# A change to a kernel

A Trainium2 kernel in raw Bass. Each change is traced through the code before it is run; then its result is given, and at the end why.

## The inputs

From the reference program:

~~~python
D_MODEL = 1024
BATCH = 1
SEQ = 512
DEPTH = 1
CONV_WIDTH = D_MODEL
CONV_KERNEL = 31
N_RET_HEADS = 8
RET_QK_DIM = D_MODEL // N_RET_HEADS
RET_V_DIM = 2 * RET_QK_DIM
RET_QK_WIDTH = N_RET_HEADS * RET_QK_DIM
RET_V_WIDTH = N_RET_HEADS * RET_V_DIM
RET_CHUNK = 128
ROPE_BASE = 10000.0
D_FF = 2816
FFN_CONV_KERNEL = 3
LN_EPS = 1e-5
DEEPNORM_ALPHA = (2.0 * DEPTH) ** 0.25
DEEPNORM_BETA = (8.0 * DEPTH) ** -0.25
N_MOD = 6
IN_SIZES = (RET_QK_WIDTH, RET_QK_WIDTH, RET_V_WIDTH, RET_V_WIDTH,
            CONV_WIDTH, CONV_WIDTH, D_MODEL, D_MODEL)
IN_WIDTH = sum(IN_SIZES)
IN_SPLITS = tuple(int(s) for s in np.cumsum(IN_SIZES)[:-1])
_first_inputs = first_inputs
_narrow_inputs = first_inputs
GRID_W = 64
CTX_LEN = 256
D_MIX = D_MODEL
HG_WIDTH = D_MIX // 2
HG_HEAD_DIM = 128
HG_HEADS = HG_WIDTH // HG_HEAD_DIM
ML_WIDTH = D_MIX - HG_WIDTH
ML_HEADS = 4
ML_V_DIM = ML_WIDTH // ML_HEADS
ML_QK_DIM = ML_V_DIM // 2
ML_QK_WIDTH = ML_HEADS * ML_QK_DIM
CONV_K = 3
def setup_inputs(seed=0):
    out = dict(first_inputs(seed))
    for name, value in second_inputs(seed + 1).items():
        if name != "x":
            out[name + "_2"] = value
    for name, value in third_inputs(seed + 2).items():
        if name != "x":
            out[name + "_3"] = value
    return out
def setup_inputs(seed=0):
    import zlib
    import numpy as np
    out = dict(_drawn_inputs(seed))
    spreads = {}
    factors = {'norm1_w_2': 3.003,
     'ml_conv_w_2': 7.916,
     'ml_conv_b_2': 115.197,
     'ml_norm_w_2': 5.507,
     'meta_tokens_3': 4.549,
     'attn_norm_g_3': 8.0,
     'mla_q_norm_g_3': 8.0,
     'w_uq_3': 3.714,
     'mla_kv_norm_g_3': 8.0,
     'ffn_norm_g_3': 8.0,
     'final_norm_g_3': 27.053}
    for name, (base, spread) in spreads.items():
        noise = np.random.default_rng([zlib.crc32(name.encode()), seed]).standard_normal(out[name].shape)
        drawn = base * np.exp(spread * noise) if base else spread * noise
        out[name] = jnp.asarray(drawn.astype(out[name].dtype))
    for name, factor in factors.items():
        out[name] = (out[name] * factor).astype(out[name].dtype)
    return out
~~~

## The kernel

This version passes the check below. Parts that the changes do not touch are left out, as marked.

~~~python
from contextlib import ExitStack
import numpy as np
import concourse.bass as bass
from concourse import mybir
F32 = mybir.dt.float32
F32R = mybir.dt.float32r
U8 = mybir.dt.uint8
I32 = mybir.dt.int32
ALU = mybir.AluOpType
ACT = mybir.ActivationFunctionType
AX = mybir.AxisListType
P = 128
# ... lines 13 to 48 left out
        self.sem, self.base = handle, 0
# ... lines 50 to 61 left out
class Core:
    def __init__(self, nc, ctx, ap):
# ... lines 64 to 87 left out
        self.sq = sb("sq", [P, 3, 512])
        self.rstd = sb("rstd", [P, 512])
        at = nc.sbuf_base
# ... lines 91 to 93 left out
        self.bank = [ctx.enter_context(nc.psum_tensor(f"bank{i}", [P, 512], F32)) for i in range(8)]
# ... lines 95 to 113 left out
        self.more = [sig(f"more{i}") for i in range(13)]
# ... lines 115 to 123 left out
        at = VEC_AT[name]
# ... lines 125 to 128 left out
        if (at, size) not in self.rounded:
# ... lines 130 to 143 left out
        at = m % PARTED * PIECE
        return self.highs[:, at:at + self.pieces[self.dense_at[m]][1]]
    def low(self, m):
        at = m % PARTED * PIECE
# ... lines 148 to 165 left out
    def make_high(self, act, m):
# ... lines 167 to 172 left out
        act.activation(self.high(m), self.raw(n), ACT.Copy).then_inc(self.high_made.sem, 1)
# ... lines 174 to 195 left out
        total, at = len(tiles) * len(cuts), 0
# ... lines 197 to 278 left out
class Dense(Pass):
    def __init__(self, k, name, src, chunks, per=1, act=None, dve=None, counts=None, ready=None, first=None):
        self.k, self.src, self.chunks, self.per = k, src, chunks, per
        self.tiles = k.plan[name]
        self.act_evict, self.dve_evict, self.counts, self.ready = act, dve, counts or {}, ready
# ... lines 284 to 318 left out
    def tensor_step(self, pe, i):
        k, cols = self.k, self.cols
        for n in range(self.per * i, self.per * (i + 1)):
# ... lines 322 to 325 left out
            for m, a, b in self.tiles[n]:
                pe.wait_ge(k.low_made.sem, m + 1)
                high, low = k.high(m), k.low(m)
                for c in range(len(self.chunks)):
                    out = self.bank(n, c)
                    for kk in range(a, b):
                        if n == 0 and c == 0 and self.ready:
                            self.ready(pe, kk - start)
# ... lines 334 to 360 left out
    def __init__(self, k, name, src, rows, act, row=None, **rest):
# ... lines 362 to 418 left out
class Norm(Pass):
    def __init__(self, k, src, whole, nt, n, mean, eps, center, gain=None, post=None, shift=None, parts=None,
                 after=None):
        self.k, self.src, self.whole, self.nt, self.n, self.center = k, src, whole, nt, n, center
        self.gain, self.post, self.shift, self.parts, self.after = gain, post, shift, parts, after
# ... lines 424 to 454 left out
    def squares(self, act):
        k = self.k
        for j in range(self.nt):
            if self.center:
                act.wait_ge(*k.dve_done(j + 1))
            elif self.after:
# ... lines 461 to 527 left out
    def ready(self, eng, j):
        if self.parts:
            eng.wait_ge(*self.k.parted(j + 1 - self.nt))
        elif self.shifts:
# ... lines 532 to 534 left out
class Halves(Pass):
    def __init__(self, k, src, parts, nt):
        self.k, self.src, self.parts, self.nt = k, src, parts, nt
        self.counts = {k.act_done: nt, k.parted: nt}
    def scalar(self, act):
        for j in range(self.nt):
            act.activation(self.parts(j)[0], self.src(j), ACT.Copy).then_inc(self.k.act_done.sem, 1)
# ... lines 542 to 566 left out
class Start(Pass):
# ... lines 568 to 582 left out
        for n, at in enumerate(B1_ROW):
            sp.dma_start(k.arena[0:1, at:at + 1024], ap["b_v"][:, 1024 * n:1024 * (n + 1)]).then_inc(k.loaded.sem, 16)
        sp.dma_start(k.arena[:, B1_QK:B1_QK + 2048].bitcast(I32), ap["masks"]).then_inc(k.masks_in.sem, 16)
    def scalar(self, act):
# ... lines 587 to 591 left out
        act.activation(k.ones_r[:, :], k.mean[0:1, 3, :], ACT.Copy).then_inc(k.constants.sem, 1)
# ... lines 593 to 635 left out
def conv_input(k, src, ready):
# ... lines 637 to 649 left out
    return Dense(k, "w_cpair", src, LAT_ONLY, 2, act_evict, dve_evict, None, ready, first=zeros)
# ... lines 651 to 670 left out
def to_tiles(k, name, src, chunks, func, dst, bias=None, ready=None):
    def act_evict(act, i, d):
        d.done(act, i)
        for c in range(len(chunks)):
            act.activation(dst(i, c), d.bank(i, c), func, **({"bias": k.v(bias, i)} if bias else {})
                           ).then_inc(*d.free(i, c))
    return Dense(k, name, src, chunks, 1, act_evict, ready=ready)
class RowParts(Pass):
    def __init__(self, k, staged):
        self.k, self.staged, self.counts = k, staged, {k.act_done: 2}
    def scalar(self, act):
        k = self.k
        self.staged.evicted(act, 2 * (DT - 1))
        for n, at in enumerate(B1_ROW):
            act.activation(k.stage_r[0:1, 1024 * n:1024 * (n + 1)], k.arena[0:1, at:at + 1024], ACT.Copy
# ... lines 686 to 688 left out
        for n, at in enumerate(B1_ROW):
# ... lines 690 to 692 left out
def conv_out(k, parts, ready):
# ... lines 694 to 696 left out
    return Dense(k, "w_conv_out", lambda kk, c: parts(kk), LAT_ONLY, 1, None, dve_evict, None, ready)
def head_values(k, h):
    return k.a(B1_V + 1024 * h, 4, 256)
def values(k, parts):
    def act_evict(act, i, d):
        d.done(act, i)
        dst = k.arena[:, B1_V + 2048 * i:B1_V + 2048 * (i + 1)].rearrange("p (h t e) -> p h t e", h=2, t=4)
        for t in range(4):
            act.activation(dst[:, :, t, :], d.bank(i, t).rearrange("p (h e) -> p h e", e=256), ACT.Copy
                           ).then_inc(*d.free(i, t))
    def row(i):
        at = B1_ROW[i // 2]
# ... lines 709 to 753 left out
def stage_retention(k):
# ... lines 755 to 760 left out
    at = [0, 512, 896, 1152]
    scale = float(P ** -0.5)
    rotated, scored, summed, mean_in, variance_in = k.more[0:5]
    roped, weighted, centred, normed, inverted = k.more[5:10]
    copied, squared, tabled = k.more[10:13]
    B = k.bank
    where = [(2, 0), (3, 0), (4, 0), (3, 384)]
    with k.nc.Block() as block:
# ... lines 769 to 776 left out
        def _(pe):
# ... lines 778 to 782 left out
            for h in range(RET_HEADS + 1):
                if h < RET_HEADS:
# ... lines 785 to 787 left out
                    for j in range(4):
                        bank, col = where[j]
                        pe.matmul(B[bank][:, col:col + 512 - j * P], qk[:, 2 * h + 1, j * P:(j + 1) * P],
                                  qk[:, 2 * h, j * P:], start=True, stop=True).then_inc(scored.sem, 1)
# ... lines 792 to 800 left out
                if h < RET_HEADS:
# ... lines 802 to 806 left out
                    mm.then_inc(summed.sem, 1)
# ... lines 808 to 814 left out
        def _(act):
            for h in range(RET_HEADS + 1):
# ... lines 817 to 823 left out
                if h < RET_HEADS:
                    act.wait_ge(*summed(h + 1))
                    for e in range(2):
                        act.activation(qk[:, 2 * h + e, :], B[6 + e][:, :], ACT.Copy).then_inc(copied.sem, 1)
# ... lines 828 to 835 left out
        def _(dve):
# ... lines 837 to 849 left out
            for h in range(RET_HEADS + 1):
                if h < RET_HEADS:
                    if h:
                        dve.wait_ge(*summed(h))
                    dve.wait_ge(*tabled(16 * (h + 1)))
                    for j in range(4):
                        bank, col = where[j]
                        dve.wait_ge(*scored(4 * h + (j + 1 if j != 1 else 4)))
# ... lines 858 to 879 left out
    for s, m in ((k.act_done, n), (rotated, n), (scored, 4 * n), (summed, n), (mean_in, n), (variance_in, n),
# ... lines 881 to 907 left out
def retention_gate(k, src):
    r, low, high = k.a(B1_QK, 16, 512), k.r(B1_QK, 16, 512), k.r(B1_V, 16, 512)
    gates = k.stage[:, :, :, :].rearrange("p a b c -> p (a b) c")
    def highs(act, i):
        act.wait_ge(*k.dve_done(i + 1))
        act.activation(high[:, i, :], r[:, i, :], ACT.Copy).then_inc(k.act_done.sem, 1)
# ... lines 914 to 933 left out
def retention_out(k):
# ... lines 935 to 937 left out
    def act_evict(act, i, d):
        act.wait_ge(*k.dve_done(i + 1))
        act.activation(high[:, i, :], k.X[:, i, :], ACT.Copy).then_inc(k.act_done.sem, 1)
# ... lines 941 to 954 left out
def residual(k, name, src, chunks, gate, alpha=1.0, ready=None, reloaded=False, x=None):
# ... lines 956 to 958 left out
    def act_evict(act, i, d):
        if i == 0:
            if reloaded:
                act.wait_ge(*k.loaded(0))
            for n in range(DT):
                act.activation(tile(n, 0), tile(n, 0), ACT.Copy, scale=alpha).then_inc(k.act_done.sem, 1)
# ... lines 965 to 971 left out
    return Dense(k, name, src, chunks, 1, act_evict if alpha != 1.0 else None, dve_evict,
                 {k.act_done: DT} if alpha != 1.0 else None, ready)
# ... lines 974 to 980 left out
def conv_up(k, src, parts, ready):
# ... lines 982 to 985 left out
    def act_evict(act, i, d):
# ... lines 987 to 995 left out
        act.activation(parts(i)[0], y[:, i % 2, 0, :512], ACT.Copy).then_inc(k.act_done.sem, 1)
# ... lines 997 to 1015 left out
    return Dense(k, "w_up", src, LAT_ONLY, 2, act_evict, dve_evict,
                 {k.act_done: 4 * FT, k.dve_done: 3 * FT, k.parted: FT}, ready)
def swiglu(k, name, src, chunks, parts, n, ready):
    widths = [b - a for a, b in chunks]
    at = [sum(widths[:c]) for c in range(len(chunks))]
# ... lines 1021 to 1026 left out
    def act_evict(act, i, d):
# ... lines 1028 to 1034 left out
        act.activation(parts(i)[0], whole(i)[:, :total], ACT.Copy).then_inc(k.act_done.sem, 1)
# ... lines 1036 to 1045 left out
    return Dense(k, name, src, chunks, 2, act_evict, dve_evict, {k.act_done: n, k.parted: n}, ready)
# ... lines 1047 to 1056 left out
def block_one(k):
# ... lines 1058 to 1078 left out
    padded = conv_input(k, h_src, first.ready)
# ... lines 1080 to 1083 left out
              RowParts(k, padded)]
    conv_norm = Norm(k, lambda j: conv_tile(k, j), lambda j: conv_tile(k, j), DT, SEQ, 0, LN_EPS, True,
                     lambda j: k.v("cln_g", j), ACT.Silu, lambda j: k.v("cln_b", j), conv_parts, conv_done)
    passes += [conv_norm, conv_out(k, conv_parts, conv_norm.ready), values(k, h)]
    run(k, passes)
    stage_rope_tables(k)
    stage_retention(k)
    gated, mixed_in = retention_gate(k, h_src), retention_out(k)
    mixed = residual(k, "w_out", h_src, LAT_ONLY, lambda n, c: k.mod1[:, 16 + n:17 + n], ALPHA,
                     parted_before(k, DT), True)
    ln1 = Norm(k, lambda j: k.X[:, j, :], lambda j: k.X[:, j, :], DT, SEQ, 0, LN_EPS, True, lambda j: k.v("ln1_g", j),
               None, lambda j: k.v("ln1_b", j), None, mixed.evicted)
    centred = k.a(B1_HIDDEN, DT, SEQ)
    second = Norm(k, lambda j: k.X[:, j, :], lambda j: centred[:, j, :], DT, SEQ, 0, LN_EPS, True,
                  lambda j: k.gain[:, 1, j:j + 1], None, lambda j: k.mod1[:, 24 + j:25 + j], h, ln1.ready)
    hidden = terms(k, B1_HIDDEN, B1_HIDDEN + FT * SEQ, FT, SEQ)
    up = conv_up(k, h_src, hidden, second.ready)
    down = residual(k, "w_down", lambda kk, c: hidden(kk), LAT_ONLY, lambda n, c: k.mod1[:, 40 + n:41 + n], ALPHA,
                    parted_before(k, FT))
    ln2 = Norm(k, lambda j: k.X[:, j, :], lambda j: k.X[:, j, :], DT, SEQ, 0, LN_EPS, True, lambda j: k.v("ln2_g", j),
               None, lambda j: k.v("ln2_b", j), None, down.evicted)
    return [Vectors(k), gated, LaterGains(k), mixed_in, Reload(k), mixed, ln1, second, up, down, LoadContext(k), ln2]
HEADS2 = 4
CH = 2 * 64
NCH = TOK // CH
B2_HIGH = A_S
B2_LOW = B2_HIGH + DT * TOK
B2_WHOLE = B2_LOW + DT * TOK
B2_WHOLE_CTX = B2_WHOLE + DT * SEQ
B2_HIDDEN = B2_WHOLE
B2_OUT = B2_WHOLE
B2_QG = B2_OUT + 512
B2_F = B2_QG + 8 * 512
B2_V = B2_F + 8 * TOK
B2_WORK = B2_V + 2 * NCH * 512
ML_QP = B2_OUT + 5 * 512
ML_KC = ML_QP + 4 * 660
ML_Q = ML_KC + 2 * 258
ML_K = ML_Q + 2 * 512
ML_O = ML_K + 2 * TOK
ML_RAW = B2_V
ML_OUT = B2_WORK
B3_HIGH = A_S
B3_LOW = B3_HIGH + DT * (META + SEQ)
LAST_HIDDEN = A_S + 8192
BOTH = [(0, CTX), (CTX, TOK)]
class SecondGains(Pass):
    def __init__(self, k):
        self.k, self.counts = k, {k.gained: 2}
    def vector(self, dve):
        k = self.k
        dve.wait_ge(k.mod_done.sem, len(k.mod_at))
        m = k.mod2[:, :, :].rearrange("p t w -> p (t w)")
        dve.tensor_tensor(m, m, k.v("b_mod", 0, 144), ALU.add).then_inc(k.gained.sem, 1)
        dve.wait_ge(*k.gained(1))
        for at, w in ((0, 0), (1, 1), (2, 0), (3, 1), (4, 0)):
            dve.scalar_tensor_tensor(k.gain[:, at, :], k.mod2[:, 24 * (at // 2) + 8:24 * (at // 2) + 16, w], 1.0,
                                     k.v(f"norm{at // 2 + 1}", 0, 8), ALU.add, ALU.mult)
        for at, m, w in ((5, 16, 1), (6, 16, 0), (7, 64, 0)):
            ins = dve.tensor_scalar(k.gain[:, at, :], k.mod2[:, m:m + 8, w], 0.5, None, ALU.mult)
        ins.then_inc(k.gained.sem, 1)
        dve.wait_ge(*k.gained(2))
def values_two(k, src):
    val = k.arena[:, B2_V:B2_V + 2 * NCH * 512].rearrange("p (s t e) -> p s t e", s=2, t=NCH)
    def act_evict(act, i, d):
        d.done(act, i)
        for t in range(NCH):
            act.activation(val[:, i, t, :], d.bank(i, t), ACT.Copy).then_inc(*d.free(i, t))
    return TokenDense(k, "w_v2", src, [P] * NCH, act_evict)
def stage_hgrn(k):
    qg = k.a(B2_QG, 8, 512)
    fpre = k.a(B2_F, 8, TOK)
    val = k.arena[:, B2_V:B2_V + 2 * NCH * 512].rearrange("p (s t e) -> p s t e", s=2, t=NCH)
    out = k.a(B2_OUT, 4, 512)
    pres = [k.arena[:, A_XC + n * TOK:A_XC + (n + 1) * TOK] for n in range(2)]
    keys = [k.arena[:, B2_WORK + n * TOK:B2_WORK + (n + 1) * TOK] for n in range(2)]
    suf = k.arena[:, B2_WORK + 2 * TOK:B2_WORK + 3 * TOK]
    both = [k.arena[:, A_XC + 2 * TOK:A_XC + 2 * TOK + 512], k.arena[:, B2_WORK + 3 * TOK:B2_WORK + 3 * TOK + 512]]
    decayed = k.rstd
    score = k.sq
# ... lines 1164 to 1170 stand in the diff
    levels = 7
    with k.nc.Block() as block:
        @block.vector
        def _(dve):
            for d in range(2):
                dve.memset(score[:, d, :], 0.0)
            dve.tensor_tensor(k.v("lb1", 0, 8), k.v("lb0", 0, 8), k.v("lb1", 0, 8), ALU.subtract
                              ).then_inc(k.dve_done.sem, 1)
            dve.wait_ge(*k.act_done(1))
            dve.tensor_scalar(k.v("lb1", 0, 8), k.v("lb0", 0, 8), -1.0, 1.0, ALU.mult, ALU.add)
        @block.scalar
        def _(act):
            act.wait_ge(*k.dve_done(1))
            act.activation(k.v("lb0", 0, 8), k.v("lb1", 0, 8), ACT.Sigmoid).then_inc(k.act_done.sem, 1)
    k.dve_done.counted(1)
    k.act_done.counted(1)
    links = []
    with k.nc.Block() as block:
        @block.scalar
        def _(act):
            def gates(n):
# ... lines 1192 to 1203 stand in the diff
        @block.tensor
# ... lines 1205 to 1211 stand in the diff
                    t = slice((c - 2) * CH, (c - 1) * CH)
                    pe.matmul(B[4][:, t], val[:, 0, c, h * P:(h + 1) * P], score[:, d, t], start=True, stop=False)
                    mm = pe.matmul(B[4][:, t], state[:, i, :], decayed[:, t], start=False, stop=True)
                mm.then_inc(summed.sem, 1)
            for n, (h, d) in enumerate(units):
# ... lines 1217 to 1224 stand in the diff
                        qx = qg[:, h, t] if lev == 0 else both[lev % 2][:, t]
                        mm = pe.matmul(B[lev % 4][:, t], kx, qx, start=True, stop=True)
                    mm.then_inc(scored.sem, 1)
                    if n and lev == 1:
                        sums(n - 1)
                pe.wait_ge(*ready(9 * n + 9))
                if n:
                    pe.wait_ge(*taken(n))
                for c in range(NCH):
                    mm = pe.transpose(B[4 + c // 4][:, (c % 4) * P:(c % 4 + 1) * P], key[:, c * CH:(c + 1) * CH],
                                      k.ident[:, :])
                mm.then_inc(turned.sem, 1)
                pe.wait_ge(*turn_copied(n + 1))
                for c in range(NCH):
                    mm = pe.matmul(B[6 + c // 4][:, (c % 4) * P:(c % 4 + 1) * P], key_t[:, c, :],
                                   val[:, 0, c, h * P:(h + 1) * P], start=True, stop=True)
                mm.then_inc(kv_done.sem, 1)
            sums(len(units) - 1)
        @block.vector
        def _(dve):
            d_ = k.dve_done
            def link(ins):
                links.append(1)
                ins.then_inc(d_.sem, 1)
                dve.wait_ge(*d_(len(links)))
            def merge(n, lev):
                h, d = units[n]
                dve.wait_ge(*scored(8 * n + lev + 1))
                dve.copy_predicated(score[:, d, :].rearrange("p (c t) -> p c t", t=CH),
                                    k.masks[:, 8 * d + lev:8 * d + lev + 1, :].to_broadcast([P, 4, CH]),
                                    B[lev % 4][:, :].rearrange("p (c t) -> p c t", t=CH)).then_inc(merged.sem, 1)
# ... lines 1256 to 1262 stand in the diff
                    kv = B[6 + c // 4][:, (c % 4) * P:(c % 4 + 1) * P]
                    at = c * CH + (CH - 1 if d == 0 else 0)
                    if i == 1:
                        link(dve.tensor_copy(state[:, i, :], kv))
                    else:
                        link(dve.scalar_tensor_tensor(state[:, i, :], state[:, i - 1, :], pre[:, at:at + 1], kv,
                                                      ALU.mult, ALU.add))
                dve.sem_inc(states.sem, 1)
            def take(n):
                h, d = units[n]
                dve.wait_ge(*summed(n + 1))
                if d == 0:
                    link(dve.tensor_scalar(out[:, h, :], B[4][:, :], float(P ** -0.5), None, ALU.mult))
                else:
                    link(dve.scalar_tensor_tensor(out[:, h, :], B[4][:, :], float(P ** -0.5), out[:, h, :],
                                                  ALU.mult, ALU.add))
                dve.sem_inc(taken.sem, 1)
            for n, (h, d) in enumerate(units):
                pre, key = pres[n % 2], keys[n % 2]
                one = k.v("lb1", 4 * d + h)
                dve.wait_ge(*gated(n + 1))
                dve.tensor_scalar(pre, pre, one, k.v("lb0", 4 * d + h), ALU.mult, ALU.add)
                dve.memset(suf, 1.0)
                link(dve.tensor_scalar(key, key, one, None, ALU.mult))
                dve.sem_inc(ready.sem, 1)
                qh, kh = 1 - d, d
                for lev in range(1, levels + 1):
                    m = 1 << (lev - 1)
                    edge = m - 1 if d == 0 else 0
                    def halves(ap):
                        return ap.rearrange("p (b s m) -> p b s m", s=2, m=m)
                    x = halves(both[lev % 2])
                    q4, p4, s4, k4 = halves(qg[:, h, :]), halves(pre), halves(suf), halves(key)
                    nctx = CTX // (2 * m)
                    if lev > 2:
                        dve.wait_ge(*scored(8 * n + lev - 1))
                    elif n:
                        dve.wait_ge(*scored(8 * n))
                    nb = TOK // (2 * m)
                    at = len(links)
                    links.extend([1, 1, 1])
                    dve.tensor_tensor(x[:, :, kh, :], k4[:, nctx:, kh, :], s4[:, nctx:, kh, :], ALU.mult
                                      ).then_inc(d_.sem, 1)
                    dve.tensor_tensor(x[:, :, qh, :], q4[:, :, qh, :], p4[:, nctx:, qh, :], ALU.mult
                                      ).then_inc(ready.sem, 1)
                    dve.wait_ge(*d_(at + 1))
# ... lines 1309 to 1315 stand in the diff
                    dve.tensor_tensor(p4[:, :, qh, :], p4[:, :, qh, :],
                                      p4[:, :, kh, edge:edge + 1].to_broadcast([P, nb, m]), ALU.mult
                                      ).then_inc(d_.sem, 1)
                    dve.wait_ge(*d_(at + 3))
                    if lev == 1:
                        if n:
                            carry(n - 1)
                        merge(n, 0)
                    if n and lev == 3:
                        take(n - 1)
                dve.tensor_tensor(decayed[:, :], qg[:, h, :], pre[:, CTX:], ALU.mult)
                link(dve.tensor_tensor(key, key, suf, ALU.mult))
                dve.sem_inc(ready.sem, 1)
# ... lines 1329 to 1335 stand in the diff
    run(k, [Norm(k, lambda j, h=h: out[:, h, :], lambda j, h=h: out[:, h, :], 1, 512, 2, RMS_EPS, False,
                 lambda j, h=h: k.v(weight, h)) for h in range(HEADS2)])
    with k.nc.Block() as block:
        @block.vector
        def _(dve):
            for h in range(HEADS2):
                dve.tensor_tensor(out[:, h, :], out[:, h, :], gates[:, h, :], ALU.mult)
def grid(ap):
    return ap.rearrange("p (r c) -> p r c", c=64)
class Zeros(Pass):
    def __init__(self, k):
        self.k, self.counts = k, {k.dve_done: 1}
    def vector(self, dve):
        dve.memset(self.k.arena[:, ML_QP:ML_Q], 0.0).then_inc(self.k.dve_done.sem, 1)
def memory_inputs(k, lat_src, src):
    pads = k.arena[:, ML_QP:ML_QP + 4 * 660].rearrange("p (t r c) -> p t r c", t=4, c=66)
    kctx = k.a(ML_KC, 2, 258)
    mq, mk = k.a(ML_Q, 2, 512), k.a(ML_K, 2, TOK)
    osig = k.a(ML_O, 4, 512)
    raw = k.a(ML_RAW, 4, TOK)
    def queries(act, i, d):
        act.wait_ge(*k.dve_done(0))
        d.done(act, i)
        act.activation(pads[:, i, 1:9, 1:65], grid(d.bank(i)), ACT.Copy).then_inc(*d.free(i))
    def keys(act, i, d):
        d.done(act, i)
        act.activation(kctx[:, i, 1:257], d.bank(i, 0), ACT.Copy).then_inc(*d.free(i, 0))
        act.activation(pads[:, 2 + i, 1:9, 1:65], grid(d.bank(i, 1)), ACT.Copy).then_inc(*d.free(i, 1))
    def outputs(act, i, d):
        d.done(act, i)
        act.activation(osig[:, i, :], d.bank(i), ACT.Sigmoid).then_inc(*d.free(i))
    def conv(dve):
        outs = [grid(mq[:, 0, :]), grid(mq[:, 1, :]), grid(mk[:, 0, CTX:]), grid(mk[:, 1, CTX:])]
        d = k.dve_done
        for t in range(2):
            of_queries.evicted(dve, t)
            for c in range(2):
                of_keys.evicted(dve, t, c)
        for tap in range(9):
            dy, dx = divmod(tap, 3)
            for t in range(4):
                x = pads[:, t, dy:dy + 8, dx:dx + 64]
                if tap:
                    dve.wait_ge(*d(4 * (tap - 1) + t + 1))
                    dve.scalar_tensor_tensor(outs[t], x, k.v("mconv_w", 9 * t + tap), outs[t], ALU.mult, ALU.add
                                             ).then_inc(d.sem, 1)
                else:
                    dve.tensor_scalar(outs[t], x, k.v("mconv_w", 9 * t), k.v("mconv_b", t), ALU.mult, ALU.add
                                      ).then_inc(d.sem, 1)
        for dx in range(3):
            for t in range(2):
                y, x, w = mk[:, t, :CTX], kctx[:, t, dx:dx + CTX], k.v("mconv_w", 9 * (2 + t) + 3 + dx)
                if dx:
                    dve.wait_ge(*d(36 + 2 * (dx - 1) + t + 1))
                    dve.scalar_tensor_tensor(y, x, w, y, ALU.mult, ALU.add).then_inc(d.sem, 1)
                else:
                    dve.tensor_scalar(y, x, w, k.v("mconv_b", 2 + t), ALU.mult, ALU.add).then_inc(d.sem, 1)
    def gates(act, i, d):
        act.wait_ge(*k.dve_done(0))
        for t in range(2):
            act.activation(mq[:, t, :], mq[:, t, :], ACT.Silu)
            act.activation(mk[:, t, :], mk[:, t, :], ACT.Silu)
        d.done(act, 0)
        for c, (a, b) in enumerate(BOTH):
            for g in range(4):
                ins = act.activation(raw[0:4, g, a:b], d.bank(0, c)[32 * g:32 * g + 4], ACT.Identity,
                                     bias=k.v("ml_gb")[32 * g:32 * g + 4])
            ins.then_inc(*d.free(0, c))
    zeros = Zeros(k)
    of_queries = Dense(k, "w_mq", lat_src, LAT_ONLY, 1, queries)
    of_keys = Dense(k, "w_mk", src, BOTH, 1, keys)
    return [zeros, of_queries, of_keys, Dense(k, "w_mo", lat_src, LAT_ONLY, 1, outputs, None, {k.dve_done: 42},
                                              first=conv), Dense(k, "w_gates", src, BOTH, 1, gates)]
def stage_mlstm(k):
    mq, mk = k.a(ML_Q, 2, 512), k.a(ML_K, 2, TOK)
    raw = k.a(ML_RAW, 4, TOK)
    val = k.arena[:, B2_V:B2_V + 2 * NCH * 512].rearrange("p (s t e) -> p s t e", s=2, t=NCH)
    out = k.a(ML_OUT, 4, 512)
    free = k.arena[:, A_S:A_S + 6 * TOK + 48]
    run = free[:, 0:2 * TOK].rearrange("p (d t) -> p d t", t=TOK)
# ... lines 1416 to 1424 left out
    B = k.bank
# ... lines 1426 to 1489 left out
    units = [(h, d) for h in range(HEADS2) for d in range(2)]
    spread, negated, clipped, weighed, scored, probed, summed, absolute, finished, bounded = k.more[0:10]
# ... lines 1492 to 1496 left out
    with k.nc.Block() as block:
        @block.tensor
        def _(pe):
            def sums(pe, n, h, d, j):
# ... lines 1501 to 1507 left out
                pe.matmul(den[:, lo:hi], k.mean[:, 3, :], prob[:, j % 2, lo:hi],
                          start=j == 0, stop=j == NCH - 1).then_inc(summed.sem, 1)
            for n, (h, d) in enumerate(units):
# ... lines 1511 to 1515 left out
                for j in range(NCH):
# ... lines 1517 to 1519 left out
                    pe.matmul(B[2 + j % 2][:, lo:hi], mk[r, h // 2, j * P:(j + 1) * P], mq[r, h // 2, lo:hi],
                              start=True, stop=True).then_inc(scored.sem, 1)
# ... lines 1522 to 1529 left out
        def _(act):
            def denominator(n):
                act.wait_ge(*summed(6 * (n + 1)))
# ... lines 1533 to 1535 left out
            for n, (h, d) in enumerate(units):
# ... lines 1537 to 1540 left out
                act.activation(negm[:, :], B[0][:, :], ACT.Copy, scale=-1.0).then_inc(negated.sem, 1)
# ... lines 1542 to 1558 left out
            denominator(len(units) - 1)
        @block.vector
        def _(dve):
# ... lines 1562 to 1566 left out
            def finish(n):
                h, d = units[n]
# ... lines 1569 to 1578 left out
            for n, (h, d) in enumerate(units):
                dve.wait_ge(*negated(n + 1))
                for j in range(NCH):
# ... lines 1582 to 1590 left out
                    dve.wait_ge(*scored(6 * n + j + 1))
                    dve.wait_ge(*weighed(6 * n + j + 1))
                    if 6 * n + j >= 2:
                        dve.wait_ge(*summed(6 * n + j - 1))
# ... lines 1595 to 1600 left out
            finish(len(units) - 1)
            steps[:] = chain
    n = len(units)
    for s, m in ((spread, n), (negated, n), (clipped, 4 * n), (weighed, 6 * n), (scored, 6 * n), (probed, 6 * n),
                 (summed, 6 * n), (absolute, n), (finished, n), (bounded, n), (d_, len(steps))):
# ... lines 1606 to 1621 left out
def block_two(k, before):
# ... lines 1623 to 1641 left out
    ready = passes[-1].ready
    for n, (a, b) in enumerate(((0, 11), (11, 22))):
        hidden = terms(k, B2_HIDDEN, B2_HIDDEN + (b - a) * TOK, b - a, TOK)
        passes.append(swiglu(k, ("ffn1_w1", n), src, BOTH, hidden, b - a, None if n else ready))
# ... lines 1646 to 1654 left out
    passes.append(to_tiles(k, "w_qg2", lat_src, LAT_ONLY, ACT.Silu, lambda i, c: qg[:, i, :], ready=passes[-1].ready))
    passes.append(to_tiles(k, "w_f2", src, BOTH, ACT.Copy, lambda i, c: fpre[:, i, slice(*BOTH[c])]))
# ... lines 1657 to 1672 left out
    up = swiglu(k, "ffn2_w1", lambda kk, c: h(kk), LAT_ONLY, hidden, FT, third.ready)
# ... lines 1674 to 1680 left out
QB = 5
# ... lines 1682 to 1685 left out
ROWS = [min(P, T3 - P * b) for b in range(QB)]
# ... lines 1687 to 1704 left out
def values_three(k, src):
    v = k.a(A3_V, QB, 512)
    def act_evict(act, i, d):
        d.done(act, i)
        for t in range(QB):
            act.activation(v[:ROWS[t], t, :], d.bank(i, t), ACT.Copy).then_inc(*d.free(i, t))
    return TokenDense(k, "w_vs", src, ROWS, act_evict)
def stage_rope3(k, tiles, rows, rot, cos, sin):
# ... lines 1713 to 1715 left out
    turned, swapped = k.more[0:2]
    with k.nc.Block() as block:
        @block.tensor
        def _(pe):
            for j, x in enumerate(tiles):
# ... lines 1721 to 1725 left out
                mm.then_inc(turned.sem, 1)
        @block.vector
        def _(dve):
            for j, x in enumerate(tiles):
                t = tmp[:rows, j % 2, :]
                dve.wait_ge(*turned(j + 1))
# ... lines 1732 to 1741 left out
    for s, m in ((turned, n), (swapped, n), (k.dve_done, 2 * n)):
        s.counted(m)
def stage_selection(k):
# ... lines 1745 to 1747 left out
    score = k.arena[:, A3_SC:A3_SC + T3]
# ... lines 1749 to 1751 left out
    weighted, scored, rectified, added = k.more[0:4]
    B = k.bank
    units = [(b, h) for b in range(1, QB) for h in range(8)]
    with k.nc.Block() as block:
        @block.tensor
        def _(pe):
# ... lines 1758 to 1760 left out
            for n, (b, h) in enumerate(units):
# ... lines 1762 to 1767 left out
                mm.then_inc(scored.sem, 1)
        @block.scalar
        def _(act):
            for n, (b, h) in enumerate(units):
                act.wait_ge(*scored(n + 1))
# ... lines 1773 to 1779 left out
        def _(dve):
# ... lines 1781 to 1790 left out
            for n, (b, h) in enumerate(units):
                s = score[:ROWS[b], :WIDTH[b]]
# ... lines 1793 to 1812 left out
    n = len(units)
    for s, m in ((weighted, 1), (scored, n), (rectified, n), (added, n), (k.dve_done, weighted.chain)):
        s.counted(m)
def stage_attention(k, query, keyf, value, bias, scale, first_tile, fetch=None):
# ... lines 1817 to 1820 left out
    scored, biased, exped, normed, turned, moved, summed, kept = k.more[0:8]
    B = k.bank
    units = [(b, h) for b in range(QB) for h in range(HEADS3)]
    N = len(units)
    with k.nc.Block() as block:
# ... lines 1826 to 1830 left out
        def _(pe):
            for i in range(N + 3):
                if i < N:
                    n, (b, h) = i, units[i]
# ... lines 1835 to 1839 left out
                    mm.then_inc(scored.sem, 1)
                if 2 <= i < N + 2:
                    n, (b, h) = i - 2, units[i - 2]
# ... lines 1843 to 1849 left out
                    mm.then_inc(turned.sem, 1)
                if i >= 3:
                    n, (b, h) = i - 3, units[i - 3]
# ... lines 1853 to 1859 left out
                    mm.then_inc(summed.sem, 1)
        @block.scalar
        def _(act):
            for i in range(N + 3):
                if 2 <= i < N + 2:
                    n, (b, h) = i - 2, units[i - 2]
                    act.wait_ge(*turned(n + 1))
                    if n >= 2:
                        act.wait_ge(*summed(n - 1))
                    full = min(b + 1, 4)
                    ins = act.activation(p_t[:, n % 2, :full, :ROWS[b]],
                                         B[4][:, :full * P].rearrange("p (t q) -> p t q", q=P)[:, :, :ROWS[b]], ACT.Copy)
                    if b == 4:
                        ins = act.activation(p_t[:ROWS[4], n % 2, 4, :ROWS[b]], B[5][:ROWS[4], :ROWS[b]], ACT.Copy)
                    ins.then_inc(moved.sem, 1)
                if i < N:
                    n, (b, h) = i, units[i]
# ... lines 1877 to 1880 left out
                if i >= 3:
                    n, (b, h) = i - 3, units[i - 3]
                    act.wait_ge(*summed(n + 1))
                    r = slice(64 * (h % 2), 64 * (h % 2) + 64)
                    act.activation(out[r, first_tile + h // 2, b * P:b * P + ROWS[b]], B[6 + n % 2][r, :ROWS[b]],
                                   ACT.Copy).then_inc(kept.sem, 1)
        @block.vector
        def _(dve):
            d = k.dve_done
            for i in range(N + 1):
                if i < N:
                    n, (b, h) = i, units[i]
                    s = s_buf[:ROWS[b], n % 3, :WIDTH[b]]
                    dve.wait_ge(*scored(n + 1))
                    if n >= 3:
                        dve.wait_ge(*turned(n - 2))
# ... lines 1897 to 1903 left out
                if i >= 1:
                    n, (b, h) = i - 1, units[i - 1]
# ... lines 1906 to 1910 left out
    for s in (scored, biased, exped, normed, turned, moved, summed, kept):
        s.counted(N)
    k.dve_done.counted(2 * N)
def stage_latent_projections(k, tables):
# ... lines 1915 to 1930 left out
    with k.nc.Block() as block:
        @block.tensor
        def _(pe):
            for n, (kind, h, c) in enumerate(outs):
# ... lines 1935 to 1942 left out
                elif kind == "k":
# ... lines 1944 to 1950 left out
        def _(act):
            act.activation(km[64:96, 0, :], misc[64:96, :], ACT.Copy)
            for n, (kind, h, c) in enumerate(outs):
                act.wait_ge(*k.pe_done(n + 1))
                cols = slice(c * half, (c + 1) * half)
                if kind == "q":
                    dst, src = qm[:96, h, cols], k.bank[n % 8][:96, :half]
                elif kind == "k":
                    dst, src = km[:64, h, cols], k.bank[n % 8][:64, :half]
                else:
                    dst, src = v[:ROWS[h], h, :], k.bank[n % 8][:ROWS[h], :]
                act.activation(dst, src, ACT.Copy).then_inc(k.act_done.sem, 1)
# ... lines 1963 to 1966 left out
    with k.nc.Block() as block:
        @block.scalar
        def _(act):
            for h in range(1, HEADS3):
                act.activation(km[64:96, h, :], km[64:96, 0, :], ACT.Copy)
def block_three(k, before):
# ... lines 1973 to 1984 left out
    norm = Norm(k, lambda j: k.X[:, j, :], lambda j: whole[:, j, :], DT, SEQ, 0, RMS_EPS, False,
                lambda j: k.v("attn_norm", j), parts=lambda j: (high[:, j, META:], low[:, j, META:]),
                after=before[-1].ready)
    run(k, before + [norm, to_tiles(k, "w_r3", src, CHUNKS3, ACT.Copy, lambda i, c: r[:, i, slice(*CHUNKS3[c])],
                                    ready=norm.ready),
                     values_three(k, rows_src),
                     to_tiles(k, "w_misc", src, CHUNKS3, ACT.Copy, lambda i, c: misc[:, i, slice(*CHUNKS3[c])])])
# ... lines 1992 to 2035 left out
    up = swiglu(k, "w_gu3", lambda kk, c: h(kk), LAT_ONLY, hidden, FT, middle.ready)
# ... lines 2037 to 2040 left out
class Store(Pass):
    def __init__(self, k, last, out):
        self.k, self.last, self.out = k, last, out
    def sync(self, sp):
        k = self.k
        rows = self.out.rearrange("(k p) t -> p k t", p=P)
        for j in range(DT):
            self.last.ready(sp, j)
# ... lines 2049 to 2069 left out
def _constants():
# ... lines 2071 to 2082 left out
    for lev in range(7):
        m = 1 << lev
# ... lines 2085 to 2121 left out
    at = np.cumsum([0, 1024, 1024, 2048, 2048, 1024, 1024, 1024, 1024])
# ... lines 2123 to 2233 left out
~~~

## The check

Each version is built for the chip and then run in the instruction-level simulator with its race detector on. The run must end, and the outputs must be finite and agree with the reference within bounds. A version can fail by a data race, a semaphore race, a deadlock, NaN or inf, wrong values, a read of memory that it has not written, or a refusal by the build. The simulator fills memory that was never written with NaN and refuses most reads of bytes that still belong to an earlier tile.

## Change 1, to the kernel above

~~~diff
--- before.py
+++ after.py
@@ -1164,7 +1164,7 @@
     spare = k.stage[:, :, :, :].rearrange("p a b c -> p (a b c)")
     key_t = spare[:, 0:TOK].rearrange("p (c d) -> p c d", d=P)
     state = spare[:, TOK:2 * TOK].rearrange("p (c d) -> p c d", d=P)
-    gated, ready, scored, merged, turned, turn_copied, kv_done, states, summed, taken = k.more[0:10]
+    gated, ready, scored, merged, turned, turn_copied, kv_done, states, summed, taken, placed = k.more[0:11]
     B = k.bank
     units = [(h, d) for h in range(HEADS2) for d in range(2)]
     order = [[0, 1, 2, 3, 4, 5], [1, 0, 5, 4, 3, 2]]
@@ -1192,12 +1192,26 @@
                 h, d = units[n]
                 act.activation(pres[n % 2], fpre[:, 2 * h + d, :], ACT.Sigmoid)
                 act.activation(keys[n % 2], fpre[:, 2 * h + d, :], ACT.Sigmoid, scale=-1.0).then_inc(gated.sem, 1)
+            def place(n, lev):
+                h, d = units[n]
+                m = 1 << (lev - 1)
+                act.wait_ge(*scored(8 * n + lev + 1))
+                if n >= 2 and lev == levels - 1:
+                    act.wait_ge(*summed(n - 1))
+                for at in range(0, P, 2 * m):
+                    s, t = (at, at + m) if d == 0 else (at + m, at)
+                    dst = score[s:s + m, d, :].rearrange("p (c t) -> p c t", t=CH)
+                    src = B[lev % 4][s:s + m, :].rearrange("p (c t) -> p c t", t=CH)
+                    ins = act.activation(dst[:, :, t:t + m], src[:, :, t:t + m], ACT.Copy)
+                ins.then_inc(placed.sem, 1)
             gates(0)
             for n in range(len(units)):
                 if n + 1 < len(units):
                     if n:
                         act.wait_ge(*taken(n))
                     gates(n + 1)
+                place(n, levels - 1)
+                place(n, levels)
                 act.wait_ge(*turned(n + 1))
                 act.activation(flat(key_t[:, 0:4, :]), B[4][:, :], ACT.Copy)
                 act.activation(flat(key_t[:, 4:6, :]), B[5][:, :256], ACT.Copy).then_inc(turn_copied.sem, 1)
@@ -1205,7 +1219,8 @@
         def _(pe):
             def sums(n):
                 h, d = units[n]
-                pe.wait_ge(*merged(8 * n + 8))
+                pe.wait_ge(*merged(6 * n + 6))
+                pe.wait_ge(*placed(2 * n + 2))
                 pe.wait_ge(*states(n + 1))
                 for i in range(2, NCH):
                     c = order[d][i]
@@ -1217,8 +1232,12 @@
                 key = keys[n % 2]
                 for lev in range(levels + 1):
                     pe.wait_ge(*ready(9 * n + lev + 1))
-                    if 8 * n + lev >= 4:
-                        pe.wait_ge(*merged(8 * n + lev - 3))
+                    if lev >= 4:
+                        pe.wait_ge(*merged(6 * n + lev - 3))
+                    elif n and lev < 2:
+                        pe.wait_ge(*merged(6 * n + lev - 1))
+                    elif n:
+                        pe.wait_ge(*placed(2 * n + lev - 3))
                     for c in range(4):
                         t = slice(c * CH, (c + 1) * CH)
                         kx = key[:, CTX + c * CH:CTX + (c + 1) * CH] if lev == 0 else both[lev % 2][:, t]
@@ -1256,7 +1275,6 @@
             def carry(n):
                 h, d = units[n]
                 pre = pres[n % 2]
-                merge(n, levels)
                 dve.wait_ge(*kv_done(n + 1))
                 for i in range(1, NCH):
                     c = order[d][i - 1]
@@ -1309,7 +1327,7 @@
                     dve.tensor_tensor(s4[:, :, kh, :], s4[:, :, kh, :],
                                       p4[:, :, qh, edge:edge + 1].to_broadcast([P, nb, m]), ALU.mult
                                       ).then_inc(d_.sem, 1)
-                    if lev > 1:
+                    if 1 < lev < levels:
                         merge(n, lev - 1)
                     dve.wait_ge(*ready(9 * n + lev + 1))
                     dve.wait_ge(*d_(at + 2))
@@ -1329,7 +1347,7 @@
             carry(len(units) - 1)
             take(len(units) - 1)
     n = len(units)
-    for s, m in ((gated, n), (ready, 9 * n), (scored, 8 * n), (merged, 8 * n), (turned, n), (turn_copied, n),
+    for s, m in ((gated, n), (ready, 9 * n), (scored, 8 * n), (merged, 6 * n), (placed, 2 * n), (turned, n), (turn_copied, n),
                  (kv_done, n), (states, n), (summed, n), (taken, n), (k.dve_done, len(links))):
         s.counted(m)
 def stage_head_norms(k, out, weight, gates):
~~~

### Trace

1. Hunks in order.
- Hunk 1: `placed` is taken from `k.more[0:11]`, index 10 of 13 signals.
- Hunk 2: a new ACT helper `place(n, lev)` copies from PSUM `B[lev % 4]` into blocks of `score` (= `k.sq`). It is called for levels 6 and 7 of each unit after `gates(n + 1)`.
- Hunk 3: `sums` waits `merged(6 * n + 6)` and `placed(2 * n + 2)`.
- Hunk 4: PE's waits for reuse of banks 0 to 3 are renumbered over `merged` and `placed`.
- Hunk 5: `merge(n, levels)` leaves `carry`.
- Hunk 6: the merge inside the level loop runs only for `1 < lev < levels`.
- Hunk 7: the final counts become `merged` 6n and `placed` 2n.

2. Counts. With `levels = 7`, `merge(n, 0)` runs at lev 1, and `merge(n, lev - 1)` at lev 2..6 gives levels 1..5. That is six per unit. `place` adds one increment per call, on its last activation, so two per unit. `n = len(units)` is 8: merged 48, placed 16. The totals match hunk 7. Eleven names against eleven signals, with thirteen built by `for i in range(13)`, also fits.

3. Bank reuse on PE. Levels 0..7 use banks 0,1,2,3,0,1,2,3.
- Unit 0, lev 4 waits `merged(1)`, the read of bank 0 at level 0. Lev 7 waits `merged(4)`, the read of level 3 in bank 3.
- Unit 1, lev 0 waits `merged(5)`: level 4 of unit 0, bank 0. Lev 1 waits `merged(6)`: level 5, bank 1. Lev 2 waits `placed(1)`: level 6, bank 2. Lev 3 waits `placed(2)`: level 7, bank 3.
- Unit 7: lev 0 waits `merged(41)`, lev 3 waits `placed(14)`.
Every overwrite follows the read of the same bank. This closes.

4. Geometry of the copies. The matmul has `kx` stationary and `qx` moving, so a partition of the bank is a key and a column a query. For d = 0, `qh, kh = 1 - d, d` puts keys in the first half of a pair. At lev 6, m = 32: `at` = 0, 64, rows 0..31 and 64..95, columns 32..63 and 96..127 of each chunk. At lev 7, m = 64: rows 0..63, columns 64..127. For d = 1 the rows start at 32 and 96, then 64, with columns at 0 and 64, then 0. These agree with the halves. Whether the masks in `_constants` name exactly those blocks is in lines left out, but the halves give the same rule. Start partitions are quadrant starts, and ScalarE may read PSUM and write SBUF. The dtype is fp32. The operands have three dims, [m, 4, m]. Nothing illegal appears.

5. Does a cycle of waits arise? In ACT's trip n, `gates(n + 1)` waits `taken(n)`, which comes from `take(n - 1)` at DVE lev 3 of unit n. That needs `summed(n)`, from PE's `sums(n - 1)` at lev 1 of unit n. `sums(n - 1)` needs `placed(2n)`, which ACT issued in trip n-1, before this wait. It also needs `states(n)`, from `carry(n - 1)` at DVE lev 1. `carry` needs `kv_done(n)`, posted by PE before unit n began. For n = 1, `sums(0)` needs `merged(6)` and `placed(2)`, all of unit 0. In the last trip there is no gates call; places 15 and 16 precede the final `sums(7)`. The order is acyclic.

6. Is `score` free when `place` writes? `score[:, d, :]` is shared by units n and n-2. `place(n, 6)` waits `summed(n - 1)`, which is unit n-2's sums complete. For n = 2 it waits `summed(1)`, unit 0. The old contents have been read. DVE's merges of unit n follow `take(n - 2)` in unit n-1, which waits the same count. `place(n, 7)` inherits the wait by ACT's program order. The initial memsets lie in an earlier block. This part closes.

7. Are the ACT writes ordered with the remaining DVE merges of the same unit? `merge` writes `score[:, d, :].rearrange(...)`, all 128 partitions and all 512 columns as its output operand, under a mask. `place(n, 6)` writes blocks of that same `score[:, d, :]`, for d = 0 in rows 0..31 and 64..95. The last merge is `merge(n, 5)`, issued by DVE at lev 6. DVE's lev 6 sequence is: the kh product; the qh product with `.then_inc(ready.sem, 1)`, which makes ready 9n + 7; `dve.wait_ge(*d_(at + 1))`; the `s4` product; `merge(n, 5)`; the `p4` product. So ready 9n + 7 is posted before `merge(n, 5)` is issued.

8. The chain to ACT for n = 0. PE lev 6 waits `ready(7)` and `merged(3)`, that is merges 0, 1, 2 only. It runs four matmuls into bank 2 and raises scored to 7. ACT's `place(0, 6)` waits `scored(8 * n + lev + 1)` = `scored(7)`; the `summed` wait is off because n < 2. Nothing in that chain comes after `merge(0, 5)`, which is merged count 6. `merge(0, 5)` waits `scored(6)` only and never looks at `placed`. Neither the ACT copy nor the DVE predicated copy waits for the other. Earlier merges 3 and 4 precede the qh product in DVE's order; merge 5 does not.

9. Does anything else order the pair? ACT's preceding instruction waits are `taken(n)`, about unit n-1, and `turned(n)` in the previous trip. PE's wait `merged(6n + 6)` is in `sums`, after both. DVE's waits at lev 6 before merge 5 are on `scored` and its own chain, and its earlier ones on `gated`, `kv_done` and `summed` are for work that does not follow `place(n, 6)`. So the pair is unordered in each of the eight units. In time they are also close: after `ready(7)` PE has four matmuls, while DVE has the `s4` product over the halves and then the 512-column merge.

10. Could the mask excuse it? The selected positions of level 5 differ from the level 6 block, so the intended values are disjoint. The declared output is nonetheless the whole `score[:, d, :]`, and the mask is data in `k.masks`, not part of an access pattern. The Trainium skill's architecture page says engines run in parallel and unsynchronised access to the same memory is a hazard. It does not say whether a predicated copy leaves unselected bytes untouched. A detector that goes by access patterns sees two writers of the same bytes. If it followed only selected elements, the pair would be clean.

11. Level 7. `place(n, 7)` waits `scored(8n + 8)`; PE lev 7 waits `ready(9n + 8)`, raised by the DVE qh product at lev 7, which follows `merge(n, 5)` and its successors in DVE order. DVE then does no merge of this unit. The next unit merges into the other d. No further overlap is found here.

12. Weighing. Counts, bank reuse, geometry and wait order hold. The fault is the unordered write of `score` by `place(n, 6)` against the full-width `merge(n, 5)`, first met in unit 0 and repeated in every unit. The remaining doubt is whether masked-off elements count as accessed. The forecast is a data race on `score`.

Verdict before the run: it fails with a data race (chance of passing: 21 in 100).

### Result

The version failed with a data race.

~~~text
RaceCondition: Single-core race (core 0)
WRITE(sq) without proper synchronization with prior op WRITE(sq) which is DVE instruction #1142, but this WRITE is only synchronized with DVE instructions through #1140.
Prior Instruction I-16216 : DVE CopyPredicated wait:S[more2]>=14 out=[dt.float32@sq_set:[[1536, 128], [1, 512]]] in=[dt.uint8@masks_set+640:[[2048, 128], [0, 4], [1, 128]], dt.float32@bank1_set:[[512, 128], [1, 512]]]  update:S[more3]++1
Current Instruction I-15473 : ACT Activation wait:S[more2]>=15 out=[dt.float32@sq_set+32:[[1536, 32], [128, 4], [1, 32]]] in=[dt.float32@bank2_set+32:[[512, 32], [128, 4], [1, 32]], 0, 1, 0] func=ActivationFunctionType.Copy 
~~~

## Trying a fix

Steps 7 and 8 found it: DVE #1142 (`more2` >= 14) is unit 0's `merge(0, 5)`, ACT's write (>= 15) is `place(0, 6)`, and DVE is covered only through #1140. The repair must make ACT wait for `merged(6 * n + 6)` before level 6; level 7 inherits it.

~~~diff
--- before.py
+++ after.py
@@ -1197,4 +1197,6 @@
                 m = 1 << (lev - 1)
                 act.wait_ge(*scored(8 * n + lev + 1))
+                if lev == levels - 1:
+                    act.wait_ge(*merged(6 * n + 6))
                 if n >= 2 and lev == levels - 1:
                     act.wait_ge(*summed(n - 1))
~~~

Six merges per unit make `merged(6 * n + 6)` the completion of `merge(n, 5)`, so both placements follow every full-width write of their unit. That merge waits for `scored(8 * n + 6)`, never for unit n's placements, so no cycle arises. No count changes. The next merges into the same half follow `take(n)`, which follows `placed(2 * n + 2)` through PE. The remaining risk is a hidden fault, such as masks in left-out lines differing from the copied blocks. Chance of passing: 90 in 100.

The patched version passed the check.

The run confirms that waiting for the unit's sixth merge ends the race and builds no deadlock; it was not run on a chip. The patch cures the fault. It gives up the overlap of level 6's copy with `merge(n, 5)`; level 7's copy already followed that merge through `ready(9 * n + 8)` and `scored(8 * n + 8)`. The kept `summed(n - 1)` wait is implied, since DVE passed it in `take(n - 2)`. Naming unit 0 rests on a base of 8 for `more[2]`, likely left by retention, whose `n` is left out.

## Why change 1 failed

The rule, from the message: the detector takes the predicated copy's whole access pattern as written, so a second engine's write into any part of it needs an order, whatever the mask selects. Before the change every merge ran on DVE, in one queue. By the halves the selected elements are disjoint; whether unselected bytes are rewritten is not shown here, so harm on a chip is unclear.

The trace in hindsight. Steps 7 and 8 decided it, and the message confirms their pair. Step 10 left open whether masked-off elements count as accessed; the full-width `out` settles that for the detector, not for the chip. Step 4 rested partly on the masks, which are left out; the patched version's pass supports its geometry. The races in the other units, claimed in step 9, follow from the code but were not reported.

To carry over. When part of a series of masked writes to one tile moves to another engine, take the masked write's whole access pattern as written and check that each masked write left behind is ordered with the new engine's write, one way or the other. A new writer that is to come second must wait for a signal that follows the masked write, not merely for one posted before it.
